# A change to a kernel

A Trainium2 kernel in raw Bass. Each change is traced through the code before it is run; then its result is given, and at the end why.

## The inputs

From the reference program:

~~~python
D_MODEL = 1024
BATCH = 1
SEQ = 256
DEPTH = 2
GRID_W = 64
CTX_LEN = 256
Q_BLOCK = 128
EPS = 1e-6
ROPE_BASE = 10000.0
N_MOD = 6
SC_WIDTH = D_MODEL // 2
SC_IN = 3 * SC_WIDTH
SC_KERNEL = 3
MLA_V = 128
MLA_NOPE = 128
MLA_ROPE = 64
MLA_HEADS = (D_MODEL - SC_WIDTH) // MLA_V
MLA_Q_RANK = 3 * D_MODEL // 8
MLA_KV_RANK = D_MODEL // 4
EVEN_IN = SC_IN + MLA_Q_RANK + MLA_KV_RANK + MLA_ROPE
MLA_SCALE = (MLA_NOPE + MLA_ROPE) ** -0.5
DIFF_WIDTH = 3 * D_MODEL // 4
DIFF_HEAD = 64
DIFF_HEADS = DIFF_WIDTH // (2 * DIFF_HEAD)
DIFF_SCALE = DIFF_HEAD ** -0.5
FNET_WIDTH = D_MODEL - DIFF_WIDTH
FNET_GROUPS = 4
FNET_GROUP_DIM = FNET_WIDTH // FNET_GROUPS
ODD_IN = 3 * DIFF_WIDTH + FNET_WIDTH
D_FF = ((8 * D_MODEL // 3 + 127) // 128) * 128
N_EXPERTS = 8
TOP_K = 2
kernel_name = 'hybrid_diffusion_conv_mla_diffattn_fnet_moe'
_drawn_inputs = setup_inputs
def setup_inputs(seed: int = 0) -> dict:
    key = jax.random.key(seed)
    ks = iter(list(jax.random.split(key, 32)))
    ne, no = (DEPTH + 1) // 2, DEPTH // 2
    D, F, E = D_MODEL, D_FF, N_EXPERTS
    def nrm(shape, std):
        return std * jax.random.normal(next(ks), shape, jnp.float32)
    def gain(shape):
        return 1.0 + nrm(shape, 0.02)
    return {
        'x': nrm((BATCH, SEQ, D), 1.0),
        'c': nrm((BATCH, D), 1.0),
        'ctx': nrm((BATCH, CTX_LEN, D), 1.0),
        'c_ctx': nrm((D,), 1.0),
        'ev_mod_w': nrm((ne, D, N_MOD * D), 0.5 * D ** -0.5),
        'ev_mod_b': nrm((ne, N_MOD * D), 0.02),
        'ev_norm_g': gain((ne, 4, D)),
        'ev_w_in': nrm((ne, D, EVEN_IN), D ** -0.5),
        'ev_conv_w': nrm((ne, SC_KERNEL, SC_WIDTH), SC_KERNEL ** -0.5),
        'ev_q_norm_g': gain((ne, MLA_Q_RANK)),
        'ev_w_uq': nrm((ne, MLA_Q_RANK, MLA_HEADS * (MLA_NOPE + MLA_ROPE)), MLA_Q_RANK ** -0.5),
        'ev_kv_norm_g': gain((ne, MLA_KV_RANK)),
        'ev_w_ukv': nrm((ne, MLA_KV_RANK, MLA_HEADS * (MLA_NOPE + MLA_V)), MLA_KV_RANK ** -0.5),
        'ev_w_out': nrm((ne, D, D), D ** -0.5),
        'ev_ffn_gate': nrm((ne, D, F), D ** -0.5),
        'ev_ffn_up': nrm((ne, D, F), D ** -0.5),
        'ev_ffn_down': nrm((ne, F, D), F ** -0.5),
        'od_mod_w': nrm((no, D, N_MOD * D), 0.5 * D ** -0.5),
        'od_mod_b': nrm((no, N_MOD * D), 0.02),
        'od_norm_g': gain((no, 4, D)),
        'od_w_in': nrm((no, D, ODD_IN), D ** -0.5),
        'od_lambda': nrm((no, 4, DIFF_HEAD), 0.1),
        'od_subln_g': gain((no, 2 * DIFF_HEAD)),
        'od_w_out': nrm((no, D, D), D ** -0.5),
        'od_router': nrm((no, D, E), D ** -0.5),
        'od_exp_gate': nrm((no, E, D, F), D ** -0.5),
        'od_exp_up': nrm((no, E, D, F), D ** -0.5),
        'od_exp_down': nrm((no, E, F, D), F ** -0.5),
    }
def setup_inputs(seed=0):
    import zlib
    import numpy as np
    out = dict(_drawn_inputs(seed))
    spreads = {}
    factors = {'ev_q_norm_g': 4.879, 'ev_kv_norm_g': 7.227, 'od_subln_g': 4.159}
    for name, (base, spread) in spreads.items():
        noise = np.random.default_rng([zlib.crc32(name.encode()), seed]).standard_normal(out[name].shape)
        drawn = base * np.exp(spread * noise) if base else spread * noise
        out[name] = __import__('jax').numpy.asarray(drawn.astype(out[name].dtype))
    for name, factor in factors.items():
        out[name] = (out[name] * factor).astype(out[name].dtype)
    return out
~~~

## The kernel

This version passes the check below. Parts that the changes do not touch are left out, as marked.

~~~python
import math
from contextlib import ExitStack
import concourse.bass as bass
import numpy as np
from concourse import mybir
ALU = mybir.AluOpType
ACT = mybir.ActivationFunctionType
AX = mybir.AxisListType
F32 = mybir.dt.float32
F32R = mybir.dt.float32r
I32 = mybir.dt.int32
P = 128
D = 1024
KD = D // P
TL = 256
T = 512
FF = 2816
NF = FF // P
NE = 8
# ... lines 20 to 22 left out
MLA_SCALE = (128 + 64) ** -0.5
DH = 6
DIFF_SCALE = 64 ** -0.5
LAM_INIT = 0.8 - 0.6 * math.exp(-0.3)
LN_EXP = "natural_log_exp_and_others"
PIECE = 2048
# ... lines 29 to 31 left out
S_WOUT, S_GU, S_DOWN, S_OIN, S_OOUT, S_MOE = 57, 61, 83, 94, 104, 108
PER_EXPERT = 33
AHEAD = 3
MOD_LAYER0 = 24
M_WOUT, M_GU, M_DOWN, M_OIN, M_OOUT, MAIN = 9, 13, 35, 46, 56, 60
MOE_STREAM = 2 + NE * PER_EXPERT + AHEAD
EARLY_SLOTS = 3
SLOTS = 11
SPLITS = 3
# ... lines 41 to 66 left out
NORM_DIM = {N_Q: QR * P, N_KV: KVR * P}
# ... lines 68 to 119 left out
def expert_order():
    order = []
# ... lines 122 to 125 left out
ORDER = expert_order()
HEAD_SUMS = (0, 1, 5)
GATHER = ORDER.index(("gu", 10, 1))
LAST_ORDER = [o for o in ORDER if o[0] == "d" or o[1]]
# ... lines 130 to 133 left out
PIECES = NE * PER_EXPERT
SLOTS_OF = 2 * P
OUT_BANKS, TURN_BANKS = (0, 1, 2, 6), (3, 4, 5, 7)
def build(nc, x_d, vec_d, cst_d, rope_d, dft_d, uq_d, ukv_d, w_d, out_d):
    sent = nc.dram_tensor("sent", (NE * SLOTS_OF, D), F32).ap()
    back = nc.dram_tensor("back", (NE * SLOTS_OF, D), F32).ap()
    with ExitStack() as ctx:
# ... lines 141 to 143 left out
        def sem(name):
            if name not in sems:
                sems[name] = ctx.enter_context(nc.semaphore(name))
            return sems[name]
        ps = ctx.enter_context(nc.psum_tensor("ps", [P, 8, 512], F32))
        raw = sb("raw", [P, SLOTS * PIECE])
        wh = sb("wh", [P, SPLITS, PIECE], F32R)
        wl = sb("wl", [P, SPLITS, PIECE], F32R)
        ah = sb("ah", [P, KD, T], F32R)
        al = sb("al", [P, KD, T], F32R)
        sh = sb("sh", [P, 2, T], F32R)
        sl = sb("sl", [P, 2, T], F32R)
        x = sb("x", [P, KD, T])
        cst = sb("cst", [P, 5, P])
        ident, ones, tri, iota, rot = (cst[:, i, :] for i in range(5))
# ... lines 159 to 162 left out
        scl = sb("scl", [P, 2, 4, KD, 2])
        eps = sb("eps", [P, 1])
# ... lines 165 to 167 left out
        small = sb("small", [P, 96])
# ... lines 169 to 213 left out
        tok = area(12288, 2, D)
        zeros = area(11264, D)
        sel = t2[:, 256:512].rearrange("p (t s) -> p t s", t=2)
        back_sel = rinv[:, 256:512].rearrange("p (t s) -> p t s", t=2)
        logit_rows, back_sel_T = t2[0:NE, 0:TL], t2[:, 0:TL]
        tok_parts = [(t, h) for h in range(2) for t in range(2)]
        o_sq = area(7680, DH, TL)
        o_rinv = o_sq
        y_o = area(0, KD, TL)
        scaled_x = x[:, :, TL:T]
# ... lines 224 to 229 stand in the diff
            o, w = VEC[name]
            return vec[:, o + a:o + (w if b is None else b)]
        router = vc("router").rearrange("p (k e) -> p k e", k=KD)
        lower = vc("mod_b0", 0, 64).rearrange("p (a b) -> p a b", a=NE)
        router_shift, shift_logits = vc("mod_b0", 64, 72), vc("mod_b0", 72, 80)
        diag = sq[:, :, :].rearrange("p a (b c) -> p (a b) c", c=P)
        def eight(at):
# ... lines 237 to 243 stand in the diff
        evac_act, evac_dve = sem("evac_act"), sem("evac_dve")
        sq_ready, ssq_done, root_ready, rinv_ready, t_ready = map(
            sem, ("sq_ready", "ssq_done", "root_ready", "rinv_ready", "t_ready"))
        consts_set = sem("consts_set")
# ... lines 248 to 250 left out
        SENT = 4
        class Pass:
            def __init__(self, no):
                self.no = no
                self.J = PIECES * no
                self.used = MAIN + PIECES * no
                self.hid = 11 * NE * no
                self.turned = 11 * NE * no
                self.done = NE * no
# ... lines 260 to 271 left out
        def _(sp):
            sp.dma_start(vec[:, :], vec_d).then_inc(vecs_loaded, 16)
            for p, (kind, i) in enumerate(RING):
                if p == 2:
                    sp.dma_start(x[:, :, :], x_d).then_inc(x_loaded, 16)
                    sp.dma_start(cst[:, :, :], cst_d).then_inc(sem("cst_loaded"), 16)
                if (kind, i) == ("main", 3):
                    sp.dma_start(rope[:, :, :], rope_d).then_inc(sem("rope_loaded"), 16)
                    sp.wait_ge(mod_lo, KD)
# ... lines 281 to 286 left out
                    sp.dma_start(ukv, ukv_d).then_inc(sem("ukv_loaded"), 16)
                if (kind, i) == ("main", M_OIN + 5):
                    sp.wait_ge(sem("y2_used"), 1)
                    sp.dma_start(dftc, dft_d[:, 0:256]).then_inc(sem("dftc_loaded"), 16)
                    sp.dma_start(dftt, dft_d[:, 256:1280].rearrange("p (a b) -> p a b", a=4)).then_inc(sem("dftt_loaded"), 16)
                if p >= EARLY_SLOTS:
                    before, j = RING[p - EARLY_SLOTS]
                    if before == "main":
                        sp.wait_ge(w_lo, j + 1)
                    else:
                        sp.wait_ge(mod_used, j + 1)
                src = s_main(i) if kind == "main" else s_mod(i)
                sp.dma_start(slot(p % EARLY_SLOTS), w_d[src]).then_inc(landed[p % EARLY_SLOTS], 16)
            still_used = (EARLY_SLOTS, SLOTS - 1, SLOTS - 2)
            for j in [j for j in range(SLOTS) if j not in still_used] + list(still_used):
                if j < EARLY_SLOTS:
                    sp.wait_ge(w_lo, MAIN - EARLY_SLOTS + j + 1)
                if j == EARLY_SLOTS + 1:
                    sp.wait_ge(sem("o_lo"), DH)
                if j == EARLY_SLOTS:
                    sp.wait_ge(res_done, RES_BEFORE[N_O2])
                if j == SLOTS - 1:
                    sp.wait_ge(sem("tok_f32"), len(tok_parts))
                if j == SLOTS - 2:
                    sp.wait_ge(sem("first_ps"), 2)
                    sp.wait_ge(sem("rows_moved"), 16 * SENT)
                sp.dma_start(slot(j), w_d[S_MOE + j]).then_inc(landed[j], 16)
            def load(J, turns, first):
                with sp.Fori(0, turns) as e:
                    for r in range(PER_EXPERT):
                        sp.wait_ge(w_lo, PER_EXPERT * e + (MAIN + J + r - SLOTS + 1))
                        sp.dma_start(slot((J + r) % SLOTS),
                                     w_d[bass.ds(PER_EXPERT * e + (S_MOE + first + r), 1)].rearrange("o p n -> (o p) n")
                                     ).then_inc(landed[(J + r) % SLOTS], 16)
                for i in range(first + PER_EXPERT * turns, PIECES):
                    J_i = J - first + i
                    sp.wait_ge(w_lo, MAIN + J_i - SLOTS + 1)
                    at = i if i < PIECES - 1 else i + 2
                    sp.dma_start(slot(J_i % SLOTS), w_d[S_MOE + at]).then_inc(landed[J_i % SLOTS], 16)
# ... lines 326 to 338 stand in the diff
            chain = [0]
            def link(ins):
                chain[0] += 1
                ins.then_inc(sem("act_chain"), 1)
                act.wait_ge(sem("act_chain"), chain[0])
            done = [0]
            def split(upto):
                while done[0] <= min(upto, MAIN - 1):
                    s = done[0]
# ... lines 348 to 350 left out
                    if s >= SPLITS:
                        act.wait_ge(w_used, s - SPLITS + 1)
# ... lines 353 to 357 left out
            def square(n, k, src):
# ... lines 359 to 364 left out
                act.activation(sq[:, j % 2, 0:W], src, ACT.Square).then_inc(sq_ready, 1)
# ... lines 366 to 371 left out
            def root(n):
                cols = cols_of(n)
# ... lines 374 to 378 left out
                act.activation(rinv[:, cols], ps[:, bank_of(n), 0:cols.stop - cols.start], ACT.Ln, bias=eps[:, 0:1],
                               scale=1.0 / NORM_DIM.get(n, D)).then_inc(root_ready, 1)
                act.wait_ge(root_ready, ROOT_AT[n] + 1)
                act.activation(rinv[:, cols], rinv[:, cols], ACT.Exp, scale=-0.5).then_inc(rinv_ready, 1)
            def modulate(n, layer, which, shift, k, b):
# ... lines 384 to 386 left out
                for i, c in enumerate(hs):
                    act.activation(b[:, i * TL:(i + 1) * TL], b[:, i * TL:(i + 1) * TL], ACT.Identity,
                                   bias=modv[:, shift + k, c:c + 1], scale=scl[:, layer, which, k, c:c + 1]).then_inc(mod_h, 1)
                act.wait_ge(mod_h, MOD_H_BEFORE[n] + len(hs) * (k + 1))
                act.activation(ah[:, k, cols_of(n)], b[:, 0:len(hs) * TL], ACT.Copy).then_inc(mod_hi, 1)
            act.wait_ge(vecs_loaded, 16)
            act.wait_ge(sem("cond_cleared"), 1)
            act.activation(condP[:, :, 0:2], vc("cond").rearrange("p (k c) -> p k c", k=KD), ACT.Silu).then_inc(cond_ready, 1)
            act.preload_act_table_set(LN_EXP)
            def rows(n):
# ... lines 397 to 399 left out
                act.activation(mod_row(n), ps[:, 6 + n % 2, 0:256], ACT.Copy).then_inc(sem("mod_rows"), 1)
# ... lines 401 to 405 left out
            act.activation(small[:, 2:4], ps[:, 5, 0:2], ACT.Exp).then_inc(sem("lam_exp"), 1)
# ... lines 407 to 417 left out
            for p in range(WIN):
# ... lines 419 to 421 left out
                act.wait_ge(w_used, p + 1)
# ... lines 423 to 427 left out
                act.activation(dst[1], ps[:, bank + 1, :], ACT.Copy).then_inc(evac_act, 1)
# ... lines 429 to 434 left out
            for c in range(HEADS):
                act.wait_ge(sem("conv_ready"), c + 1)
                act.activation(ah[:, c, :], b_gate[:, c, :], ACT.Copy).then_inc(sem("conv_hi"), 1)
# ... lines 438 to 471 left out
            def exp_e(i):
                n = units[i][2]
                return act.activation(pr_e[:, i % 2, 0:n], ps[:, i % 2, 0:n], ACT.Exp, bias=small[:, 16 + i:17 + i],
                                      scale=MLA_SCALE, accum_out=small[:, 32 + i:33 + i])
# ... lines 476 to 576 left out
            for p in range(10):
                s = M_OIN + p
                split(s + 2)
                act.wait_ge(w_used, s + 1)
                bank = evac_banks(("i", p))[0]
                if p == 9:
                    act.activation(f_o[:, :, :], ps[:, bank:bank + 2, 0:TL], ACT.Copy).then_inc(evac_act, 1)
                elif p >= 6:
                    c = (p - 6) * 256
                    act.activation(v_o[:, :, c:c + 256],
                                   ps[:, bank:bank + 2, :].rearrange("p b (t n) -> p (b t) n", t=2),
                                   ACT.Copy).then_inc(evac_act, 1)
                elif p >= 3:
                    act.activation(k_o[:, 2 * p - 6:2 * p - 4, :], ps[:, bank:bank + 2, :], ACT.Copy).then_inc(evac_act, 1)
                else:
                    act.activation(q_o[:, 2 * p:2 * p + 2, :], ps[:, bank:bank + 2, 0:TL], ACT.Copy).then_inc(evac_act, 1)
            act.wait_ge(sem("four_ps"), 1)
            act.activation(mid[:, :, :].rearrange("p a b -> p (a b)"),
                           ps[:, 0:2, :].rearrange("p a b -> p (a b)"), ACT.Copy).then_inc(sem("four_mid"), 1)
# ... lines 596 to 599 left out
            def exp_o(i):
                for m in range(2):
                    ins = act.activation(pr_o[:, i % 2, m, :], ps[:, 2 * (i % 2) + m, :], ACT.Exp,
                                         bias=small[:, 16 + 2 * i + m:17 + 2 * i + m], scale=DIFF_SCALE,
                                         accum_out=small[:, 40 + 2 * i + m:41 + 2 * i + m])
                return ins
            def out_o(u):
                h, j, _, _ = ounits[u]
                act.activation(o_o[:, h, j * P:(j + 1) * P], ps[:, 6 + u % 2, 0:P], ACT.Copy).then_inc(sem("diff_out"), 1)
# ... lines 609 to 614 left out
            def head_squares(n):
                act.wait_ge(sem("diff_out"), 4 * n + 4)
                act.activation(two_heads(o_sq, n), two_heads(o_o, n), ACT.Square).then_inc(sem("osq_ready"), 1)
            def head_root(*groups):
# ... lines 619 to 622 left out
                for n in groups:
                    act.wait_ge(sem("oln"), n + 1)
                    act.activation(two_heads(o_rinv, n), two_heads(o_rinv, n), ACT.Exp, scale=-0.5).then_inc(sem("oroot"), 1)
            attention("diff", ounits, exp_o, out_o)
            head_squares(DH // 2 - 1)
            for h in range(DH):
# ... lines 629 to 631 left out
                act.activation(ah[:, h, 0:TL], o_o[:, h, :], ACT.Copy).then_inc(sem("o_hi"), 1)
            def first_split(j):
                act.wait_ge(landed[j], 16 * (early_landings[j] + 1))
                act.wait_ge(w_used, MAIN - SPLITS + j + 1)
                for h in range(2):
                    act.activation(wh[:, j, half(h)], slot(j)[:, half(h)], ACT.Copy).then_inc(w_hi, 1)
            for p in range(4):
                s = M_OOUT + p
                split(s + 2)
                if p == 0:
                    act.wait_ge(sem("shift_ps"), 1)
                    act.activation(shiftB.rearrange("p a b -> p (a b)"), ps[:, 6:8, :].rearrange("p a b -> p (a b)"),
                                   ACT.Copy).then_inc(sem("shift_ready"), 1)
                act.wait_ge(w_used, s + 1)
                bank = evac_banks(("t", p))[0]
                squares(N_OY, lambda k: ps[:, bank + k % 2, 0:TL], chunks=(2 * p, 2 * p + 1))
                act.activation(y_o[:, 2 * p:2 * p + 2, :], ps[:, bank:bank + 2, 0:TL], ACT.Copy).then_inc(evac_act, 1)
# ... lines 649 to 651 left out
            for k in range(KD):
                squares(N_O2, lambda k: x[:, k, 0:TL], lambda k: act.wait_ge(res_done, 4 * KD + k + 1), chunks=(k,))
                act.activation(scaled_x[:, k, :], x[:, k, 0:TL], ACT.Copy, scale=scl[:, 1, 2, k, 0:1]).then_inc(sem("x_scaled"), 1)
            root(N_O2)
            act.wait_ge(sem("top_ready"), 1)
            for t in range(2):
                act.activation(ex[:, t, :], L[:, t, :], ACT.Exp, bias=neg_top[:, t:t + 1]).then_inc(sem("ex_ready"), 1)
# ... lines 659 to 667 left out
            def gathered(count):
                act.wait_ge(sem("xe_ps"), count)
                act.activation(xeh[:, :, :].rearrange("p a b -> p (a b)"),
                               ps[:, 6:8, :].rearrange("p a b -> p (a b)"), ACT.Copy).then_inc(sem("xe_h"), 1)
            def experts(no):
                at = Pass(no)
                def split_next(e, j):
                    J = at.J + j
                    act.wait_ge(landed[J % SLOTS], 3 * 16 * e + 16 * (early_landings[J % SLOTS] + J // SLOTS + 1))
                    act.wait_ge(w_used, PER_EXPERT * e + at.used + max(j - SPLITS + 1, 0))
                    for h in range(2):
                        act.activation(wh[:, J % SPLITS, piece_half(h)], slot(J % SLOTS)[:, piece_half(h)], ACT.Copy).then_inc(w_hi, 1)
                def silu(g, used):
                    act.wait_ge(w_used, used)
                    gu = ps[:, g % 2, :].rearrange("p (b w c) -> p b w c", b=2, w=2)
                    act.activation(silu_t(g).rearrange("p (b c) -> p b c", b=2), gu[:, :, 0, :], ACT.Silu
                                   ).then_inc(sem("moe_silu"), 1)
                def hidden_hi(e, g):
# ... lines 686 to 692 stand in the diff
                def body(e, order, turn):
                    hidden_hi(e, 0)
                    for q, (kind, g, half) in enumerate(order):
                        if kind == "gu" and half == 1:
                            silu(g, PER_EXPERT * e + (at.used + 2 + q + 1))
                        if q == GATHER and order is ORDER:
                            gathered(e + (at.done + 1))
                        if order is ORDER or q + 2 + AHEAD < 2 + len(LAST_ORDER):
# ... lines 701 to 703 left out
                    result(e, len(order), 2 if order is ORDER else 1)
                if no:
                    act.wait_ge(w_lo, MAIN + at.J)
                    for j in range(AHEAD):
                        split_next(0, j)
                    gathered(at.done)
                else:
                    first_gathered()
                split_next(0, AHEAD)
                silu(0, at.used + 2)
                split_next(0, AHEAD + 1)
# ... lines 715 to 733 stand in the diff
            def link(ins):
                chain[0] += 1
                ins.then_inc(sem("dve_chain"), 1)
                dve.wait_ge(sem("dve_chain"), chain[0])
            done = [0]
            def split(upto):
                while done[0] <= min(upto, MAIN - 1):
                    s = done[0]
                    for h in range(2):
                        dve.wait_ge(w_hi, 2 * s + h + 1)
                        ins = dve.tensor_tensor(wl[:, s % SPLITS, half(h)], slot(ring_slot("main", s))[:, half(h)],
                                                wh[:, s % SPLITS, half(h)].bitcast(F32), ALU.subtract)
                    ins.then_inc(w_lo, 1)
                    done[0] += 1
# ... lines 748 to 775 left out
            def residual_add(n, layer, which, k, b):
                dve.wait_ge(t_ready, T_AT[n, k] + 1)
                for i, c in enumerate(halves_of(n)):
                    dve.scalar_tensor_tensor(
                        out=x[:, k, c * TL:(c + 1) * TL], in0=b[:, i * TL:(i + 1) * TL],
                        scalar=scl[:, layer, which, k, c:c + 1], in1=x[:, k, c * TL:(c + 1) * TL],
                        op0=ALU.mult, op1=ALU.add).then_inc(res_done, 1)
# ... lines 783 to 794 left out
            def take_modulation(layer, lo, hi):
                modv = (mod0, mod1)[layer][:, 2 * lo:2 * hi, :].rearrange("p (i a c) s -> p i a c s", a=2, c=2)
                bias = vc(f"mod_b{layer}", 4 * lo, 4 * hi).rearrange("p (i a c s) -> p i a c s", a=2, c=2, s=2)
# ... lines 798 to 812 left out
            dve.memset(eps[:, :], EPS).then_inc(consts_set, 1)
# ... lines 814 to 816 left out
            dve.tensor_tensor(small[0:64, 0:2], lam[0:64, :, 0], lam[0:64, :, 1], ALU.mult).then_inc(sem("lam_prod"), 1)
# ... lines 818 to 820 left out
            dve.tensor_tensor(pick_rows, pick_rows, ident[:, 96:98], ALU.add).then_inc(sem("pick_ready"), 1)
# ... lines 822 to 897 left out
            def attention(name, units, scale, scaled, out):
# ... lines 899 to 901 left out
                for i in range(len(units) + 3):
                    if i < len(units):
                        n = units[i][2]
                        dve.wait_ge(s_("scores"), i + 1)
                        cols = slice(16 + nm * i, 16 + nm * (i + 1))
# ... lines 907 to 914 left out
                    if 1 <= i <= len(units):
                        u = i - 1
                        dve.wait_ge(s_("exp"), u + 1)
                        cols = slice(sums + nm * u, sums + nm * (u + 1))
# ... lines 919 to 924 left out
            def out_e(u):
                h, j, _, _ = units[u]
                cols = slice(j * P, (j + 1) * P)
# ... lines 928 to 996 left out
            dve.wait_ge(w_used, M_DOWN + NF // 2)
# ... lines 998 to 1004 left out
            dve.memset(small[:, 9:10], 0.0).then_inc(sem("y2_used"), 1)
            modulate(N_O1)
            for p in range(10):
                split(M_OIN + p + 2)
                if p == 7:
                    dve.wait_ge(sem("shift_logits"), 1)
                    dve.tensor_copy(shift_logits, ps[:, 6, 0:NE]).then_inc(sem("shift_taken"), 1)
                    dve.tensor_tensor(diag, ident[:, None, :].broadcast_to([P, KD, P]),
                                      mod1[:, 24:24 + KD, 0:1].broadcast_to([P, KD, P]), ALU.mult).then_inc(sem("diag_ready"), 1)
# ... lines 1014 to 1029 left out
            for h in range(DH + 1):
                if h % 2 == 0 and h < DH:
                    dve.wait_ge(sem("oroot"), h // 2 + 1)
                if h < DH:
                    dve.scalar_tensor_tensor(out=o_o[:, h, :], in0=o_o[:, h, :], scalar=small[:, 8:9],
                                             in1=o_rinv[:, h, :], op0=ALU.mult, op1=ALU.mult).then_inc(sem("o_ready"), 1)
# ... lines 1036 to 1040 left out
            def first_split(j):
                for h in range(2):
                    dve.wait_ge(w_hi, 2 * (MAIN + j) + h + 1)
                    ins = dve.tensor_tensor(wl[:, j, half(h)], slot(j)[:, half(h)], wh[:, j, half(h)].bitcast(F32), ALU.subtract)
                ins.then_inc(w_lo, 1)
# ... lines 1046 to 1051 left out
            dve.tensor_tensor(logit_rows, ps[0:NE, 5, 0:TL], rinv[0:NE, 0:TL], ALU.mult).then_inc(sem("logit_rows"), 1)
# ... lines 1053 to 1055 left out
            dve.tensor_scalar(neg_top, top, -1.0, None, ALU.mult).then_inc(sem("top_ready"), 1)
# ... lines 1057 to 1087 left out
            link(dve.tensor_tensor(ex, ex, picked, ALU.mult))
            link(dve.tensor_reduce(ex_sum, ex, AX.X, ALU.add))
            link(dve.reciprocal(ex_sum, ex_sum))
            link(dve.tensor_tensor(ex, ex, ex_sum[:, :, None].broadcast_to(by_expert), ALU.mult))
            link(dve.scalar_tensor_tensor(out=L, in0=iota[:, None, 0:NE].broadcast_to(by_expert), scalar=float(SLOTS_OF), in1=picked,
                                          op0=ALU.mult, op1=ALU.mult))
            link(dve.tensor_tensor(L, L, rank, ALU.add))
            dve.tensor_reduce(row_max, L, AX.X, ALU.max)
            link(dve.tensor_reduce(row_sum, L, AX.X, ALU.add))
# ... lines 1097 to 1103 stand in the diff
            for t in range(2):
                ins = dve.tensor_scalar(back_sel[:, t, :], back_sel[:, t, :], ex[:, t, NE - 1:NE], None, ALU.mult)
            ins.then_inc(sem("back_sel"), 1)
            link(dve.tensor_tensor(L, L, row_max[:, :, None].broadcast_to(by_expert), ALU.is_equal))
# ... lines 1108 to 1113 stand in the diff
            summed_rows = [0]
            def sum_rows(count):
                dve.wait_ge(sem("gates_ready"), 1)
                dve.wait_ge(sem("rows_back"), 16 * 4 * count)
                for t in range(2):
                    dve.tensor_scalar(first_row[:, t, :], first_row[:, t, :], gate_first[:, t:t + 1], None, ALU.mult
                                      ).then_inc(sem("rows_summed"), 1)
                for t in range(2):
                    dve.wait_ge(sem("rows_summed"), summed_rows[0] + t + 1)
                    dve.scalar_tensor_tensor(out=last_row[:, t, :], in0=last_row[:, t, :], scalar=gate_last[:, t:t + 1],
                                             in1=first_row[:, t, :], op0=ALU.mult, op1=ALU.add).then_inc(sem("rows_summed"), 1)
                summed_rows[0] += 4
# ... lines 1126 to 1135 left out
            def experts(no):
                at = Pass(no)
                def split_next(e, j):
                    J = at.J + j
                    for h in range(2):
                        dve.wait_ge(w_hi, 2 * PER_EXPERT * e + (2 * (MAIN + J) + h + 1))
                        ins = dve.tensor_tensor(wl[:, J % SPLITS, piece_half(h)], slot(J % SLOTS)[:, piece_half(h)],
                                                wh[:, J % SPLITS, piece_half(h)].bitcast(F32), ALU.subtract)
                    ins.then_inc(w_lo, 1)
                def hidden(g, count):
                    dve.wait_ge(sem("moe_silu"), count)
                    gu = ps[:, g % 2, :].rearrange("p (b w c) -> p b w c", b=2, w=2)
                    dve.tensor_tensor(hh(g).rearrange("p (b c) -> p b c", b=2), silu_t(g).rearrange("p (b c) -> p b c", b=2),
                                      gu[:, :, 1, :], ALU.mult).then_inc(sem("moe_hid"), 1)
# ... lines 1150 to 1173 left out
                if not no:
                    dve.wait_ge(sem("back_sel_ps"), 1)
                    dve.tensor_copy(back_sel_T, ps[:, 2, 0:TL]).then_inc(sem("back_sel_T"), 1)
                split_next(0, AHEAD + 1)
                with dve.Fori(0, NE - 1) as e:
                    body(e, ORDER, TURN)
                body(NE - 1, LAST_ORDER, LAST_TURN)
                if not no:
                    sum_rows(1)
# ... lines 1183 to 1212 stand in the diff
            last = slot(ring_slot("main", WIN - 1)).rearrange("p (k c) -> p k c", k=KD)
            pool.tensor_copy(last[:, :, 192:256], last[:, :, 128:192]).then_inc(sem("key_doubled"), 1)
            pool.wait_ge(evac_dve, evacs(("gu", 0), "dve"))
            pool.memset(zeros, 0.0).then_inc(sem("zeros_set"), 1)
            pool.wait_ge(sem("zeros_set"), 1)
# ... lines 1218 to 1224 left out
            for c in range(SENT):
                pool.indirect_dma_start(sent[:, :], rows(c), tok[:, c % 2, :], None).then_inc(sem("rows_moved"), 16)
            pool.wait_ge(sem("rows_moved"), 16 * SENT)
            def keep(e, at):
                pool.wait_ge(sem("y_ready"), e + (at.done + 2))
                pool.dma_start(back[bass.ds(SLOTS_OF * e + P * at.no, P), :].rearrange("s (a f) -> s a f", a=4), y
                               ).then_inc(sem("rows_moved"), 16)
            def experts(no):
                at = Pass(no)
                def fetch(e, after):
                    if after is not None:
                        pool.wait_ge(sem("xe_ps"), after)
                    pool.dma_start(came, sent[bass.ds(SLOTS_OF * e + P * no, P), :].rearrange("s (a f) -> s a f", a=4)
                                   ).then_inc(sem("came"), 16)
                if no:
                    fetch(0, at.done - 1)
                fetch(1, at.done if no else None)
                with pool.Fori(0, NE - 2) as e:
# ... lines 1243 to 1251 stand in the diff
                                            ).then_inc(sem("rows_back"), 16)
# ... lines 1253 to 1258 stand in the diff
                pool.wait_ge(sem("rows_moved"), 16 * (SENT + NE))
                experts(1)
# ... lines 1261 to 1267 stand in the diff
            def mm3(out, lh, ll, rh, rl, start, stop):
                pe.matmul(out, lh, rh, start=start, stop=False)
                pe.matmul(out, lh, rl, start=False, stop=False)
                return pe.matmul(out, ll, rh, start=False, stop=stop)
            summed = [0]
            def sum_square(n, k, parts=1, first=None, last=None):
# ... lines 1274 to 1277 left out
                cols = cols_of(n)
                W = cols.stop - cols.start
# ... lines 1280 to 1319 left out
            def half_piece(s, bank, h, ready=None, between={}):
                b = s % SPLITS
                cols = slice(h * TL, (h + 1) * TL)
                for c in range(2):
                    for k in range(KD):
# ... lines 1325 to 1329 left out
                        if c == 1 and k == KD - 1:
                            mm.then_inc(w_used if h else sem("half_used"), 1)
                        if (c, k) in between:
                            between[c, k]()
            def piece(s, W, first=None, widths=(P, P), tokens=False):
                pe.wait_ge(w_lo, s + 1)
# ... lines 1336 to 1353 left out
                mm.then_inc(w_used, 1)
# ... lines 1355 to 1359 left out
            pe.matmul(ps[:, 5, 0:2], ones[0:64, :], small[0:64, 0:2], start=True, stop=True).then_inc(sem("lam_sums"), 1)
# ... lines 1361 to 1483 left out
            for f in range(NF):
# ... lines 1485 to 1492 left out
                mm.then_inc(w_used if f % 2 else sem("f_used"), 1)
# ... lines 1494 to 1586 left out
            def gather(count):
                pe.wait_ge(sem("came"), 16 * count)
                for k in range(KD):
                    mm = pe.transpose(ps[:, 6 + k // 4, (k % 4) * P:(k % 4 + 1) * P], came[:, k // 2, (k % 2) * P:(k % 2 + 1) * P], ident)
# ... lines 1591 to 1594 left out
            def experts(no):
                at = Pass(no)
                def gate_up(J, g, half, e):
                    b = J % SPLITS
                    pe.wait_ge(w_lo, PER_EXPERT * e + (MAIN + J + 1))
                    for k in range(4):
                        kk = 4 * half + k
# ... lines 1602 to 1616 stand in the diff
                    for b in range(2):
                        mm = pe.transpose(ps[:, 5, b * P:(b + 1) * P], hh(g)[:, b * P:(b + 1) * P], ident)
                    mm.then_inc(sem("hid_T"), 1)
                def body(e, order, turn):
                    for q, (kind, g, half) in enumerate(order):
                        J = at.J + 2 + q
                        if (kind, g, half) == ("gu", 0, 0):
                            pe.wait_ge(sem("xe_h"), e + (at.done + 1))
                            pe.wait_ge(sem("xe_l"), e + (at.done + 1))
                        if (kind, g) == ("d", 0):
                            pe.wait_ge(sem("y_ready"), e + (at.done + 1))
# ... lines 1628 to 1634 stand in the diff
                            g = turn[q]
                            if q >= GATHER - 1:
# ... lines 1637 to 1643 stand in the diff
                for half in range(2):
                    if not no:
                        pe.wait_ge(sem("first_xe_h"), half + 1)
                        pe.wait_ge(sem("first_xe_l"), half + 1)
                    gate_up(at.J + half, 0, half, 0)
                turn_hidden(0, at.hid + 1)
                if not no:
                    pe.wait_ge(sem("back_sel"), 1)
                    for t in range(2):
                        mm = pe.transpose(ps[:, 2, t * P:(t + 1) * P], back_sel[:, t, :], ident)
                    mm.then_inc(sem("back_sel_ps"), 1)
# ... lines 1655 to 1679 stand in the diff
    return [(h, j, T, 0) for h in range(DH) for j in range(2)]
def _chunked(w):
    return w.reshape(-1, P, w.shape[-1]).transpose(1, 0, 2)
def _columns(w):
    n = w.shape[1] // 256
    return w.reshape(KD, P, n, 256).transpose(2, 1, 0, 3).reshape(n, P, PIECE)
def _rows(w):
    n = w.shape[0] // 256
    return w.reshape(n, 2, P, D).transpose(0, 2, 1, 3).reshape(n, P, PIECE)
# ... lines 1689 to 1717 left out
def kernel(x, c, ctx, c_ctx, ev_mod_w, ev_mod_b, ev_norm_g, ev_w_in, ev_conv_w, ev_q_norm_g, ev_w_uq,
# ... lines 1719 to 1722 left out
    A = np.asarray
# ... lines 1724 to 1740 left out
    order = [w[:, 0:512]]
# ... lines 1742 to 1745 left out
    at = S_WOUT
# ... lines 1747 to 1751 left out
    gate, up, down = A(od_exp_gate)[0], A(od_exp_up)[0], A(od_exp_down)[0]
    pieces = stream[S_MOE:]
# ... lines 1754 to 1776 left out
~~~

## The check

Each version is built for the chip and then run in the instruction-level simulator with its race detector on. The run must end, and the outputs must be finite and agree with the reference within bounds. A version can fail by a data race, a semaphore race, a deadlock, NaN or inf, wrong values, a read of memory that it has not written, or a refusal by the build. The simulator fills memory that was never written with NaN and refuses most reads of bytes that still belong to an earlier tile.

## Change 1, to the kernel above

~~~diff
--- before.py
+++ after.py
@@ -224,6 +224,7 @@
         xeh, xel = (a[:, 4:6, :].rearrange("p a b -> p (a b)").rearrange("p (k s) -> p k s", k=KD) for a in (ah, al))
         came, y = (x[:, a:a + 4, TL:T] for a in (0, 4))
         first_row, last_row, spare_row = (raw[:, n * PIECE:(n + 1) * PIECE].rearrange("p (t f) -> p t f", t=2) for n in range(3))
+        out_x = raw[:, 3 * PIECE:4 * PIECE].rearrange("p (k n) -> p k n", k=KD)
         silu_t = lambda g: sq[:, 0, (g % 2) * 256:(g % 2 + 1) * 256]
         hh = lambda g: sq[:, 1, (g % 2) * 256:(g % 2 + 1) * 256]
         def vc(name, a=0, b=None):
@@ -237,7 +238,8 @@
             return small[:, at:at + 16].rearrange("p (t e) -> p t e", t=2)
         L, ex, picked, rank = eight(16), eight(32), eight(48), eight(64)
         top, neg_top, ex_sum, tok_rinv, gate_first, gate_last = (small[:, at:at + 2] for at in (10, 12, 14, 80, 82, 84))
-        row_max, row_sum, out_ss, out_rinv = (small[:, at:at + 2] for at in (86, 88, 90, 94))
+        row_max, row_sum, half_eps, out_rinv = (small[:, at:at + 2] for at in (86, 88, 90, 94))
+        half_ss = small[:, 16:20]
         vecs_loaded, x_loaded, even_loaded, odd_loaded = map(sem, ("vecs_loaded", "x_loaded", "even_loaded", "odd_loaded"))
         landed = [sem(f"landed{i}") for i in range(SLOTS)]
         w_hi, w_lo, w_used = map(sem, ("w_hi", "w_lo", "w_used"))
@@ -326,13 +328,18 @@
             load(SLOTS, NE - 1, SLOTS)
             sp.wait_ge(sem("count_ready"), 1)
             most = sp.value_load(cnt[0:1, 0:1], min_val=0, max_val=TL)
+            def store(no):
+                for n in range(4):
+                    t, at = n // 2, 4 * (n % 2)
+                    sp.wait_ge(sem("out_ready"), 16 * no + 4 * n + 4)
+                    sp.dma_start(out_d[:, at:at + 4, t * P:(t + 1) * P], out_x[:, at:at + 4, t * P:(t + 1) * P]
+                                 ).then_inc(sem("stored"), 16)
+            store(0)
             with sp.If(most > P):
-                sp.wait_ge(sem("rows_summed"), 4)
+                sp.wait_ge(sem("stored"), 16 * 4)
                 load(PIECES, NE - 1, 0)
-            for n in range(4):
-                t, at = n // 2, 4 * (n % 2)
-                sp.wait_ge(sem("out_ready"), 4 * n + 4)
-                sp.dma_start(out_d[:, at:at + 4, t * P:(t + 1) * P], x[:, at:at + 4, t * P:(t + 1) * P]).then_inc(sem("stored"), 16)
+                store(1)
+                sp.wait_ge(sem("stored"), 16 * 8)
             sp.wait_ge(sem("stored"), 16 * 4)
         @block.scalar
         def _(act):
@@ -686,7 +693,10 @@
                     act.wait_ge(sem("hid_T"), 11 * e + (at.turned + g + 1))
                     act.activation(sh[:, g % 2, 0:256], ps[:, 5, 0:256], ACT.Copy).then_inc(sem("hT_hi"), 1)
                 def result(e, pieces, banks):
-                    act.wait_ge(w_used, PER_EXPERT * e + at.used + 2 + pieces)
+                    if banks == 2:
+                        act.wait_ge(w_used, PER_EXPERT * e + at.used + 2 + pieces)
+                    else:
+                        act.wait_ge(sem("y_half"), no + 1)
                     act.wait_ge(sem("rows_moved"), 16 * e + 16 * (SENT + at.done))
                     act.activation(y[:, 0:2 * banks, :], ps[:, 3:3 + banks, :].rearrange("p b (t n) -> p (b t) n", t=2), ACT.Copy
                                    ).then_inc(sem("y_ready"), 1)
@@ -715,19 +725,32 @@
                 with act.Fori(0, NE - 1) as e:
                     body(e, ORDER, TURN)
                 body(NE - 1, LAST_ORDER, LAST_TURN)
+            def output(no):
+                act.preload_act_table_set(LN_EXP)
+                for h in range(2):
+                    cols = slice(512 * h, 512 * h + 512)
+                    for t in range(2):
+                        act.wait_ge(sem("y_sum"), 4 * no + 2 * h + t + 1)
+                        act.activation(spare_row[:, t, cols], last_row[:, t, cols], ACT.Square, accum_out=half_ss[:, 2 * h + t:2 * h + t + 1]
+                                       ).then_inc(sem("y_ss"), 1)
+                        act.wait_ge(sem("y_ss"), 4 * no + 2 * h + t + 1)
+                        if h == 0:
+                            act.activation(half_eps[:, t:t + 1], half_ss[:, t:t + 1], ACT.Identity, bias=eps[:, 0:1], scale=1.0 / D
+                                           ).then_inc(sem("y_half_eps"), 1)
+                        else:
+                            act.wait_ge(sem("y_half_eps"), 2 * no + t + 1)
+                            act.activation(out_rinv[:, t:t + 1], half_ss[:, 2 + t:3 + t], ACT.Ln, bias=half_eps[:, t:t + 1], scale=1.0 / D
+                                           ).then_inc(sem("y_root"), 1)
+                            act.wait_ge(sem("y_root"), 4 * no + 2 * t + 1)
+                            act.activation(out_rinv[:, t:t + 1], out_rinv[:, t:t + 1], ACT.Exp, scale=-0.5).then_inc(sem("y_root"), 1)
+                act.wait_ge(sem("y_root"), 4 * no + 4)
+                act.activation(last_row[:, 1, 0:512], last_row[:, 1, 0:512], ACT.Copy, scale=out_rinv[:, 1:2]).then_inc(sem("y_norm_act"), 1)
             experts(0)
+            output(0)
             with act.If(most > P):
+                act.preload_act_table(ACT.Silu)
                 experts(1)
-            act.preload_act_table_set(LN_EXP)
-            for t in range(2):
-                act.wait_ge(sem("y_sum"), 2 * t + 2)
-                act.activation(spare_row[:, t, :], last_row[:, t, :], ACT.Square, accum_out=out_ss[:, t:t + 1]).then_inc(sem("y_ss"), 1)
-                act.wait_ge(sem("y_ss"), t + 1)
-                act.activation(out_rinv[:, t:t + 1], out_ss[:, t:t + 1], ACT.Ln, bias=eps[:, 0:1], scale=1.0 / D).then_inc(sem("y_root"), 1)
-                act.wait_ge(sem("y_root"), 2 * t + 1)
-                act.activation(out_rinv[:, t:t + 1], out_rinv[:, t:t + 1], ACT.Exp, scale=-0.5).then_inc(sem("y_root"), 1)
-                act.wait_ge(sem("y_root"), 2 * t + 2)
-                act.activation(last_row[:, t, 0:512], last_row[:, t, 0:512], ACT.Copy, scale=out_rinv[:, t:t + 1]).then_inc(sem("y_norm"), 1)
+                output(1)
         @block.vector
         def _(dve):
             chain = [0]
@@ -1097,7 +1120,6 @@
             dve.tensor_scalar(rows_of[:, 2:4], row_max, -1.0, None, ALU.add)
             dve.scalar_tensor_tensor(out=rows_of[:, 0:2], in0=row_sum, scalar=-1.0, in1=row_max, op0=ALU.add, op1=ALU.subtract
                                      ).then_inc(sem("rows_ready"), 1)
-            dve.memset(out_ss, 0.0).then_inc(sem("y_ready"), 1)
             for t in range(2):
                 ins = dve.tensor_scalar(back_sel[:, t, :], iota, rank[:, t, NE - 1:NE], -1.0, ALU.subtract, ALU.is_equal)
             link(ins)
@@ -1108,6 +1130,7 @@
             link(dve.tensor_tensor(L, L, ex, ALU.mult))
             link(dve.tensor_reduce(gate_last, L, AX.X, ALU.add))
             link(dve.tensor_tensor(ex, ex, L, ALU.subtract))
+            dve.memset(half_ss, 0.0).then_inc(sem("y_ready"), 1)
             dve.tensor_reduce(gate_first, ex, AX.X, ALU.add).then_inc(sem("gates_ready"), 1)
             dve.wait_ge(sem("count_ready"), 1)
             most = dve.value_load(cnt[0:1, 0:1], min_val=0, max_val=TL)
@@ -1183,30 +1206,43 @@
                 dve.wait_ge(w_used, at.used + PIECES)
                 dve.wait_ge(sem("rows_moved"), 16 * (SENT + at.done + NE - 1))
                 dve.tensor_copy(y[:, 2:4, :], ps[:, 4, :].rearrange("p (t n) -> p t n", t=2)).then_inc(sem("y_rest"), 1)
+            def rest(no):
+                at = Pass(no)
+                dve.wait_ge(w_used, at.used + PIECES)
+                dve.wait_ge(sem("rows_moved"), 16 * (SENT + at.done + NE - 1))
+                dve.tensor_copy(y[:, 2:4, :], ps[:, 4, :].rearrange("p (t n) -> p t n", t=2)).then_inc(sem("y_rest"), 1)
+            def output(no):
+                for h in range(2):
+                    cols = slice(512 * h, 512 * h + 512)
+                    for t in range(2):
+                        dve.wait_ge(sem("rows_summed"), 4 * no + t + 3)
+                        dve.wait_ge(sem("y_ps"), 4 * no + 2 * h + t + 1)
+                        dve.tensor_tensor(last_row[:, t, cols], last_row[:, t, cols], ps[:, OUT_BANKS[2 * t + h], :], ALU.add
+                                          ).then_inc(sem("y_sum"), 1)
+                for t, h in ((0, 0), (0, 1), (1, 1)):
+                    cols = slice(512 * h, 512 * h + 512)
+                    dve.wait_ge(sem("y_root"), 4 * no + 2 * t + 2)
+                    dve.tensor_scalar(last_row[:, t, cols], last_row[:, t, cols], out_rinv[:, t:t + 1], None, ALU.mult
+                                      ).then_inc(sem("y_norm_dve"), 1)
+                for t in range(2):
+                    tk = slice(t * P, (t + 1) * P)
+                    for k in range(KD):
+                        dve.wait_ge(sem("y_turned"), 4 * no + 2 * t + k // 4 + 1)
+                        dve.scalar_tensor_tensor(out=out_x[:, k, tk], in0=ps[:, TURN_BANKS[2 * t + k // 4], (k % 4) * P:(k % 4 + 1) * P],
+                                                 scalar=scl[:, 1, 3, k, 0:1], in1=x[:, k, tk], op0=ALU.mult, op1=ALU.add
+                                                 ).then_inc(sem("out_ready"), 1)
             experts(0)
+            rest(0)
+            output(0)
             with dve.If(most > P):
+                dve.wait_ge(sem("y_ps"), 4)
                 dve.memset(back_sel_T, 0.0).then_inc(sem("back_sel_T"), 1)
+                dve.wait_ge(sem("y_root"), 4)
+                dve.memset(half_ss, 0.0).then_inc(sem("ss_cleared"), 1)
                 experts(1)
-                sum_rows(3)
-            dve.wait_ge(sem("back_sel_T"), 1)
-            dve.memset(small[:, 0:1], 0.0).then_inc(sem("rows_final"), 1)
-            for t in range(2):
-                for h in range(2):
-                    dve.wait_ge(sem("y_ps"), 2 * t + h + 1)
-                    cols = slice(512 * h, 512 * h + 512)
-                    dve.tensor_tensor(last_row[:, t, cols], last_row[:, t, cols], ps[:, OUT_BANKS[2 * t + h], :], ALU.add
-                                      ).then_inc(sem("y_sum"), 1)
-            for t in range(2):
-                dve.wait_ge(sem("y_root"), 2 * t + 2)
-                dve.tensor_scalar(last_row[:, t, 512:D], last_row[:, t, 512:D], out_rinv[:, t:t + 1], None, ALU.mult
-                                  ).then_inc(sem("y_norm_hi"), 1)
-            for t in range(2):
-                tk = slice(t * P, (t + 1) * P)
-                for k in range(KD):
-                    dve.wait_ge(sem("y_turned"), 2 * t + k // 4 + 1)
-                    dve.scalar_tensor_tensor(out=x[:, k, tk], in0=ps[:, TURN_BANKS[2 * t + k // 4], (k % 4) * P:(k % 4 + 1) * P],
-                                             scalar=scl[:, 1, 3, k, 0:1], in1=x[:, k, tk], op0=ALU.mult, op1=ALU.add
-                                             ).then_inc(sem("out_ready"), 1)
+                rest(1)
+                sum_rows(2)
+                output(1)
         @block.gpsimd
         def _(pool):
             pool.wait_ge(*ring_landed("main", WIN - 1))
@@ -1243,9 +1279,6 @@
                     keep(e, at)
                     fetch(e + 2, e + (at.done + 1))
                 keep(NE - 2, at)
-                pool.wait_ge(sem("rows_moved"), 16 * (SENT + at.done + NE - 1))
-                pool.wait_ge(w_lo, MAIN + at.J + PIECES - SLOTS + 2)
-                fetch_rows()
             def fetch_rows():
                 for c in range(4):
                     pool.indirect_dma_start((first_row, last_row)[c // 2][:, c % 2, :], None, back[:, :], rows(c)
@@ -1253,6 +1286,9 @@
             pool.wait_ge(sem("count_ready"), 1)
             most = pool.value_load(cnt[0:1, 0:1], min_val=0, max_val=TL)
             experts(0)
+            pool.wait_ge(sem("rows_moved"), 16 * (SENT + NE - 1))
+            pool.wait_ge(w_lo, MAIN + PIECES - SLOTS + 2)
+            fetch_rows()
             with pool.If(most > P):
                 pool.wait_ge(sem("y_rest"), 1)
                 keep(NE - 1, Pass(0))
@@ -1261,7 +1297,7 @@
                 pool.wait_ge(sem("y_rest"), 2)
                 keep(NE - 1, Pass(1))
                 pool.wait_ge(sem("rows_moved"), 16 * (SENT + 2 * NE))
-                pool.wait_ge(sem("rows_back"), 16 * 8)
+                pool.wait_ge(sem("rows_back"), 16 * 4)
                 fetch_rows()
         @block.tensor
         def _(pe):
@@ -1602,15 +1638,17 @@
                         mm = mm3(ps[:, g % 2, :], xeh[:, kk, :], xel[:, kk, :], wh[:, b, k * 512:(k + 1) * 512],
                                  wl[:, b, k * 512:(k + 1) * 512], kk == 0, kk == KD - 1)
                     mm.then_inc(w_used, 1)
-                def down(J, g, e):
+                def down(J, g, e, halves=False):
                     b = J % SPLITS
                     pe.wait_ge(w_lo, PER_EXPERT * e + (MAIN + J + 1))
                     pe.wait_ge(sem("hT_lo"), 11 * e + (at.turned + g + 1))
-                    for f in range(2):
-                        for c in range(2):
-                            w0 = f * D + c * 512
-                            mm = mm3(ps[:, 3 + c, :], sh[:, g % 2, f * P:(f + 1) * P], sl[:, g % 2, f * P:(f + 1) * P],
-                                     wh[:, b, w0:w0 + 512], wl[:, b, w0:w0 + 512], g == 0 and f == 0, g == 10 and f == 1)
+                    order = [(f, c) for c in range(2) for f in range(2)] if halves else [(f, c) for f in range(2) for c in range(2)]
+                    for f, c in order:
+                        w0 = f * D + c * 512
+                        mm = mm3(ps[:, 3 + c, :], sh[:, g % 2, f * P:(f + 1) * P], sl[:, g % 2, f * P:(f + 1) * P],
+                                 wh[:, b, w0:w0 + 512], wl[:, b, w0:w0 + 512], g == 0 and f == 0, g == 10 and f == 1)
+                        if halves and (f, c) == (1, 0):
+                            mm.then_inc(sem("y_half"), 1)
                     mm.then_inc(w_used, 1)
                 def turn_hidden(g, count):
                     pe.wait_ge(sem("moe_hid"), count)
@@ -1628,7 +1666,7 @@
                         if kind == "gu":
                             gate_up(J, g, half, e)
                         else:
-                            down(J, g, e)
+                            down(J, g, e, order is LAST_ORDER and g == 10)
                         if q == GATHER and order is ORDER:
                             gather(e + (at.done + 1))
                         if q in turn:
@@ -1637,7 +1675,7 @@
                                 pe.wait_ge(sem("hT_lo"), 11 * e + (at.turned + (g or 11)))
                             turn_hidden(g, 11 * e + (at.hid + (g or 11) + 1))
                 if no:
-                    pe.wait_ge(sem("y_rest"), no)
+                    pe.wait_ge(sem("out_ready"), 16 * no)
                     gather(at.done)
                     pe.wait_ge(sem("xe_h"), at.done)
                     pe.wait_ge(sem("xe_l"), at.done)
@@ -1655,25 +1693,29 @@
                 with pe.Fori(0, NE - 1) as e:
                     body(e, ORDER, TURN)
                 body(NE - 1, LAST_ORDER, LAST_TURN)
+            def output(no):
+                pe.wait_ge(sem("back_sel_T"), no + 1)
+                pe.wait_ge(sem("y_ready"), NE * (no + 1) + 1)
+                for h in range(2):
+                    if h:
+                        pe.wait_ge(sem("y_rest"), no + 1)
+                    for t in range(2):
+                        pe.matmul(ps[:, OUT_BANKS[2 * t + h], :], back_sel_T[:, t * P:(t + 1) * P], y[:, 2 * h:2 * h + 2, :], start=True, stop=True
+                                  ).then_inc(sem("y_ps"), 1)
+                for t in range(2):
+                    for k in range(KD):
+                        if (t, k) == (1, 0):
+                            pe.wait_ge(sem("y_norm_act"), no + 1)
+                        elif k % 4 == 0:
+                            pe.wait_ge(sem("y_norm_dve"), 3 * no + t + k // 4 + 1)
+                        mm = pe.transpose(ps[:, TURN_BANKS[2 * t + k // 4], (k % 4) * P:(k % 4 + 1) * P], last_row[:, t, k * P:(k + 1) * P], ident)
+                        if k % 4 == 3:
+                            mm.then_inc(sem("y_turned"), 1)
             experts(0)
+            output(0)
             with pe.If(most > P):
                 experts(1)
-            pe.wait_ge(sem("rows_final"), 1)
-            pe.wait_ge(sem("y_ready"), NE + 1)
-            pe.wait_ge(sem("y_rest"), 1)
-            for t in range(2):
-                for h in range(2):
-                    pe.matmul(ps[:, OUT_BANKS[2 * t + h], :], back_sel_T[:, t * P:(t + 1) * P], y[:, 2 * h:2 * h + 2, :], start=True, stop=True
-                              ).then_inc(sem("y_ps"), 1)
-            for t in range(2):
-                for k in range(KD):
-                    if k == 0:
-                        pe.wait_ge(sem("y_norm"), t + 1)
-                    if k == 4:
-                        pe.wait_ge(sem("y_norm_hi"), t + 1)
-                    mm = pe.transpose(ps[:, TURN_BANKS[2 * t + k // 4], (k % 4) * P:(k % 4 + 1) * P], last_row[:, t, k * P:(k + 1) * P], ident)
-                    if k % 4 == 3:
-                        mm.then_inc(sem("y_turned"), 1)
+                output(1)
 def mla_units():
     return [(h, j, T if j < 2 else TL, 0 if j < 2 else TL) for h in range(HEADS) for j in range(4)]
 def diff_units():
~~~

### Trace

1. Hunks in order.
 - Names: `out_x` = `raw` slot 3; `half_eps` takes columns 90:92 in place of `out_ss`; `half_ss` = `small[:, 16:20]`.
 - SP: `store(no)` writes `out_d` from `out_x`. It is called unconditionally, and again inside the `If`. Semaphores `out_ready`, `stored`.
 - ACT `result`: the last expert waits on `y_half` instead of `w_used`.
 - ACT `output(no)`: squares per half, `y_ss`, `y_half_eps`, `y_root`, `y_norm_act`.
 - DVE: the `out_ss` memset is removed and a `half_ss` memset with `y_ready` is placed later. `rest(no)` and `output(no)` are added and the old tail removed.
 - Pool: `fetch_rows()` and its two waits move out of `experts`; the `rows_back` count in the branch becomes 16*4.
 - PE: `down` gets `halves`; pass 1 waits on `out_ready`; `output(no)` uses banks (0,1,2,6) and (3,4,5,7).

2. `half_ss` lies on columns 16:20, which are `L` (16:32). Does the memset destroy a live `L`? The last readers are `link(dve.tensor_reduce(gate_last, L, ...))` and `link(dve.tensor_tensor(ex, ex, L, ALU.subtract))`, and both are linked, so each has completed before the memset. The following reduce reads `ex` (32:48) and writes 82:84. No clash.

3. The first `y_ready` now comes later on DVE. PE waits for `y_ready` >= 1 at ("d", 0) of expert 0. The DVE increment stands before `experts(0)` in DVE order and needs nothing from that PE point in the printed lines. The ACT increments need `w_used` past the downs, or for the last expert `y_half` from inside its last down, and the downs themselves follow that wait. The count is therefore still 1 from DVE, then one per expert from ACT, reaching NE+1 = 9.

4. `down(..., halves=True)` for g == 10 of the last expert: the order is (0,0), (1,0), (0,1), (1,1). Bank 3 gets its final group at (1,0), where `y_half` is incremented; bank 4 is finished at (1,1), where `w_used` is incremented. The start flag needs g == 0, so it is not involved; the stop flag is at f == 1 for both banks. The two increments go on different matmuls. ACT then reads only bank 3 (`banks` = 1, `ps[:, 3:4, :]`) while PE writes bank 4: different banks. ACT also waits for `rows_moved` 16*7 + 16*4 = 176, so `y` has been read out by keep of expert 6. Sound.

5. Pool: after `experts(0)` it waits for `rows_moved` 16*(4+7) = 176 and `w_lo` MAIN + 264 - 11 + 2 = MAIN + 255. Pieces 0..254 are then split. Piece 253 uses slot 0 and 254 uses slot 1, exactly `first_row` and `last_row`. These are the same waits as the removed lines with no = 0. `sum_rows(1)` in DVE `experts(0)` waits for `rows_back` 64, which four fetches give. DVE has passed all its `w_lo` increments before it waits there, so there is no cycle.

6. `out_x` is slot 3, holding piece 256 last. DVE reads it for `wl` and ACT before that (`w_hi`), long before DVE writes `out_x` in `output`. `load(SLOTS, NE - 1, SLOTS)` reaches only piece 263 (slot 10), so no pass 0 load overwrites slot 3. `spare_row` is slot 2, piece 255; ACT writes it after `y_sum`, which DVE issues after all splits. Closed.

7. DVE tail. The hunk at 1183 begins with three context lines at the indentation of the body of `experts(no)`, right after `if not no: sum_rows(1)`:
 `dve.wait_ge(w_used, at.used + PIECES)`
 `dve.wait_ge(sem("rows_moved"), 16 * (SENT + at.done + NE - 1))`
 `dve.tensor_copy(y[:, 2:4, :], ps[:, 4, :]...).then_inc(sem("y_rest"), 1)`
 They have no minus sign. The added `rest(no)` has the same three lines. The calls are `experts(0)`, then `rest(0)`, then `output(0)`. Is the copy done twice per pass? The hunk header counts 30 old lines, which include those three, so they belong to the kept code. The copy therefore runs once inside `experts(0)`, giving `y_rest` = 1, and again in `rest(0)`, giving `y_rest` = 2. The second pair of waits is already satisfied (w_used at MAIN + 264, rows_moved at 176).

8. Who reads `y[:, 2:4, :]` meanwhile? PE `output(0)`: `pe.wait_ge(sem("back_sel_T"), 1)`, `pe.wait_ge(sem("y_ready"), 9)`, two h = 0 matmuls, then for h = 1 `pe.wait_ge(sem("y_rest"), no + 1)`, that is >= 1. The first copy satisfies it. PE then reads `y[:, 2:4, :]` as the moving operand of two matmuls into banks 1 and 6. The second DVE copy writes the same bytes. Is there an order between them? DVE waits on nothing from PE between the two copies: `y_ps` is only waited for in `output`, after `rest(0)`. PE waits only for 1, not 2. So the second write and the PE reads are unordered. The architecture page of the Trainium skill says engines run in parallel and only semaphores order them, and unsynchronised access to one memory is a hazard. Equal values in both copies do not remove the overlap.

9. Could timing hide it? The second copy follows the first directly on DVE. PE is either already waiting at `y_rest` or still on h = 0. In both cases no edge exists, and a race detector looks at the order. This path is outside the `If`, so it runs on every input.

10. Bank 4: the second copy reads it, and PE transposes write it as TURN_BANKS[1]. Those wait for `y_norm_dve` >= 2, issued by DVE after `rest(0)` and, through `y_root`, after completed work. `y_norm_dve` 2 comes behind the copy in DVE's strict FIFO. No trouble is established there.

11. Remaining places. ACT `output`: half 0's `half_eps` holds ss0/D + eps, half 1 is fed to Ln with that bias: the sum is complete. `last_row[:, 1, 0:512]` is scaled by ACT; DVE scales (0,0), (0,1), (1,1): disjoint, all four covered. PE waits: t=0,k=0 → dve 1; k=4 → dve 2; t=1,k=0 → act 1; t=1,k=4 → 0+1+1+1 = 3. Right. `out_ready` reaches 16 and SP waits for 4, 8, 12, 16. In the branch, `y_rest` already at 2 would let the pass 1 waits (`y_rest` >= 2) through early, a second consequence if it is taken; whether it is depends on the router counts.

12. Weighing: the double copy of `y[:, 2:4, :]` against PE's h = 1 matmuls is unordered on every schedule and comes in the unconditional part. The branch fault comes later and is conditional. No deadlock and no illegal operand was found. The duplicated values agree, so the numbers would probably be right, but the race detector should report a DVE write against a PE read in SBUF. Forecast: a data race.

Verdict before the run: it fails with a data race (chance of passing: 5 in 100).

### Result

The version failed with a data race.

~~~text
RaceCondition: Single-core race (core 0)
WRITE(x) without proper synchronization with prior op WRITE(x) which is DVE instruction #1329, but this WRITE is only synchronized with DVE instructions through #1326.
Prior Instruction I-5157 : DVE TensorCopy wait:S[rows_moved]>=176 out=[dt.float32@x_set+3328:[[4096, 128], [512, 2], [1, 256]]] in=[dt.float32@ps_set+2048:[[4096, 128], [1, 512]]]  update:S[y_rest]++1
Current Instruction I-5160 : DVE TensorCopy wait:S[rows_moved]>=176 out=[dt.float32@x_set+3328:[[4096, 128], [512, 2], [1, 256]]] in=[dt.float32@ps_set+2048:[[4096, 128], [1, 512]]]  update:S[y_rest]++1
~~~

## Trying a fix

Step 7 found the duplicate: I-5157 ends `experts(0)` and I-5160 is `rest(0)`. The message reports their DVE write against write of `y` in `x`, with DVE order seen only through #1326, before #1329; not step 8's PE read. One copy must go; `rest(no)` stays.

~~~diff
--- before.py
+++ after.py
@@ -1204,7 +1204,4 @@
                 if not no:
                     sum_rows(1)
-                dve.wait_ge(w_used, at.used + PIECES)
-                dve.wait_ge(sem("rows_moved"), 16 * (SENT + at.done + NE - 1))
-                dve.tensor_copy(y[:, 2:4, :], ps[:, 4, :].rearrange("p (t n) -> p t n", t=2)).then_inc(sem("y_rest"), 1)
             def rest(no):
                 at = Pass(no)
~~~

Each pass now makes one copy and one `y_rest` increment, so the waits of PE and Pool for 1 and then 2 name the right copy, and the PE reads of `y[:, 2:4, :]` follow the only write. `rest(0)` still comes after `sum_rows(1)`, so no new cycle arises. The remaining risk is a second fault in the output tail or the second pass that this early stop hid; the printed semaphore counts agree there. Chance of passing: 83 in 100.

The patched version passed the check.

The run confirms that a single copy per pass clears the report; the patched version was not run on a chip. The patch cures the fault and keeps `rest(no)`, giving up no overlap. The second pass's lines were not proven separately. The forecast's "the only write" is too strong: ACT's `result` with `banks` = 2 also writes `y[:, 2:4, :]` for experts 0 to 6. The remaining DVE copy is the last expert's only write there.

## Why change 1 failed

The deciding rule is the checker's own, shown by its message: a second VectorE write to bytes that VectorE has written needs an order after the completion of the first, and queue order on that engine did not satisfy it. Before the change each pass made this copy once, so no such pair existed.

For the reported pair on a chip, the Trainium skill's page on PSUM gives VectorE a strict FIFO queue, and both copies carry the same values from an unchanged bank 4, so harm is unlikely (not run). If `most > P`, the extra increment leaves `y_rest` at 2 before pass 1. `pool.wait_ge(sem("y_rest"), 2)` then passes early and `keep(NE - 1, Pass(1))` could store old columns, a real fault (not run).

The trace in hindsight. The forecast of a data race was right, and step 7 decided it. Steps 8, 9 and 12 developed it only as a DVE write against PE's reads of `y[:, 2:4, :]`, so the trace never tested the two DVE writes against each other. The PE pair does lack an order in the code, but no run reports it.

Step 12 was wrong to expect the report to name a PE read. Step 8's "DVE waits on nothing from PE between the two copies" is also wrong as written: `rest(0)` waits for `w_used`, which PE increments, but that wait is already met and says nothing of the h = 1 reads. Its "`y_ps` is only waited for in `output`" is wrong too, since DVE also has `dve.wait_ge(sem("y_ps"), 4)` inside the `If`; that wait also comes after `rest(0)`. The conclusion of step 8 stands.

The counts in steps 5 and 11 hold, and so does the early `y_rest` in step 11. The patched version has neither that fault nor the unordered PE read, since pass 0 then increments `y_rest` once.

To carry over. When a change adds a helper that takes over a function's tail, check in the diff that the old tail is marked as removed. If both remain, test the two copies against each other on their own engine as well as against other engines' readers, and recount the semaphore they both increment.
